# A change to a kernel

A Trainium2 kernel in Tile for eight cores. Each change is traced through the code before it is run; then its result is given, and at the end why.

## The inputs

From the reference program:

~~~python
D_MODEL = 1024
BATCH = 1
SEQ = 1024
DEPTH = 1
PLE_DIM = 256
EPS = 1e-6
GMLP_WIDTH = 1024
GMLP_GROUPS = 4
GMLP_GROUP_DIM = GMLP_WIDTH // GMLP_GROUPS
GMLP_CHUNK = 128
HGRN_HEADS = 8
HGRN_KEY_DIM = 128
HGRN_VAL_DIM = 128
HGRN_FORGET_WIDTH = HGRN_HEADS * HGRN_KEY_DIM
HGRN_WIDTH = HGRN_HEADS * HGRN_VAL_DIM
HGRN_CHUNK = 32
COL_SIZES = (GMLP_WIDTH, GMLP_WIDTH, GMLP_WIDTH, HGRN_FORGET_WIDTH, HGRN_FORGET_WIDTH, HGRN_WIDTH, HGRN_WIDTH, D_MODEL, D_MODEL)
IN_COLS = sum(COL_SIZES)
SPLIT_POINTS = tuple(int(c) for c in np.cumsum(COL_SIZES)[:-1])
kernel_name = "hybrid_gmlp_hgrn2_gated_block"
_first_inputs = setup_float32
_narrow_inputs = setup_float32
~~~

The reference program's inputs, by name, type and shape, before any split over the cores:

~~~text
x: bfloat16 [1, 1024, 1024]
p: bfloat16 [1, 1, 1024, 256]
w_in: bfloat16 [1, 1024, 9216]
gmlp_ln_g: bfloat16 [1, 1024]
gmlp_ln_b: bfloat16 [1, 1024]
gmlp_w_s: bfloat16 [1, 4, 128, 128]
gmlp_b_s: bfloat16 [1, 4, 128]
hgrn_lb_logits: bfloat16 [2, 1024]
hgrn_norm_g: bfloat16 [1, 8, 128]
w_branch_a: bfloat16 [1, 1024, 1024]
w_branch_b: bfloat16 [1, 1024, 1024]
w_out: bfloat16 [1, 1024, 1024]
g_pre: bfloat16 [1, 1024]
g_post: bfloat16 [1, 1024]
w_ple: bfloat16 [1, 256, 1024]
w_ple_gate: bfloat16 [1, 1024, 1024]
b_ple_gate: bfloat16 [1, 1024]
g_ple: bfloat16 [1, 1024]
~~~

## The kernel

This version passes the check below.

~~~python
from concourse import mybir, bass
import concourse.tile as tile
from concourse.libnrt import get_dma_mask_from_physical, logical_to_physical_core_id, PhysicalAddress
BF = mybir.dt.bfloat16
F16 = mybir.dt.float16
F32 = mybir.dt.float32
ACT = mybir.ActivationFunctionType
OP = mybir.AluOpType
AX = ("core_a", "core_b", "hbm")
EPS = 1e-6
FLOOR = 1e-4
POOL = mybir.EngineType.Pool
def input_shard_spec():
    return {
        "x": (None, AX, None),
        "gmlp_ln_g": (None, AX),
        "gmlp_ln_b": (None, AX),
        "gmlp_w_s": (None, ("core_a", "core_b"), None, None),
        "gmlp_b_s": (None, ("core_a", "core_b"), None),
        "hgrn_lb_logits": (None, AX),
        "hgrn_norm_g": (None, AX, None),
    }
def kernel(tc, ins, outs):
    nc = tc.nc
    out = outs[0]
    G = [list(range(8))]
    V, S, P, T, Y = nc.vector, nc.scalar, nc.gpsimd, nc.tensor, nc.sync
    x = ins["x"][0]
    win = ins["w_in"][0].rearrange("(k p) c -> p k c", p=128)
    with (
        tc.sbuf_pool(name="sb", bufs=1) as sb,
        tc.sbuf_pool(name="wk", bufs=2) as wk,
        tc.psum_pool(name="psA", bufs=1) as psA,
        tc.psum_pool(name="psB", bufs=4) as psB,
        tc.psum_pool(name="psC", bufs=3) as psC,
    ):
        def st(shape, dt=BF, name=None, tag=None):
            return sb.tile(shape, dt, name=name, tag=tag or name)
        def wt(shape, dt, name, tag):
            return wk.tile(shape, dt, name=name, tag=tag)
        def pa(shape, dt, name):
            return psA.tile(shape, dt, name=name, tag="a")
        def pb(shape, dt, name):
            return psB.tile(shape, dt, name=name, tag="b")
        def pc(shape, dt, name):
            return psC.tile(shape, dt, name=name, tag="c")
        hT = st([128, 8, 8, 128], BF, "hT")
        r_st = st([128, 8, 16], F32, "r_st")
        r_g = [st([128, 8, 2, 64], F16, f"r_g{w}") for w in range(2)]
        r_ya = [st([128, 8, 64], BF, f"r_ya{w}") for w in range(2)]
        r_ob = [st([128, 8, 64], BF, f"r_ob{w}") for w in range(2)]
        xo = st([128, 1024], BF, "xo")
        r_out = st([128, 8, 1024], BF, "r_out")
        coll = tc.collective(
            replica_groups=G,
            shared_outs=[hT[:], r_st[:], r_g[0][:], r_g[1][:], r_ya[0][:], r_ya[1][:], r_ob[0][:], r_ob[1][:], xo[:], r_out[:]],
            sems=17,
        )
        with coll as cc, tc.manual_schedule():
            xm = st([128, 1024], BF, "xm")
            Y.dma_start(out=xm[:, 0:512], in_=x[:, 0:512])
            S.dma_start(out=xm[:, 512:1024], in_=x[:, 512:1024])
            w = {}
            S.preload_act_table_set("exp_and_others")
            def load_w(name, col, width=128):
                w[name] = st([128, 8, width], BF, "w_" + name)
                Y.dma_start(out=w[name][:], in_=win[:, :, bass.ds(spid * width + col * 1024, width)])
            def cload(shape, src, name, dt=BF, eng=Y):
                t = st(shape, dt, name)
                eng.dma_start(out=t[:], in_=src)
                return t
            gpr = cload([8, 128], ins["g_pre"][0].rearrange("(k p) -> k p", p=128), "gpr", eng=S)
            lbl = cload([128, 2], ins["hgrn_lb_logits"].rearrange("a p -> p a"), "lbl", eng=S)
            zz = st([128, 512], BF, "zz")
            V.memset(zz[:].bitcast(F32), 0.0)
            def warm(widths):
                for n in widths:
                    wps = pc([128, 512], F32, "warm")
                    T.matmul(wps[:, 0:n], zz[:, 0:128], zz[:, 0:n], start=True, stop=True)
            warm([512] * 7)
            nh = st([128, 8], F32, "nh")
            P.memset(nh[:], -0.5)
            ident = st([128, 128], BF, "ident")
            P.memset(ident[:], 1.0)
            P.affine_select(out=ident[:], in_=ident[:], pattern=[[-1, 128]], compare_op=OP.is_equal,
                            fill=0.0, base=0, channel_multiplier=1)
            msk = st([128, 128], BF, "msk")
            P.memset(msk[:], 1.0)
            P.affine_select(out=msk[:], in_=msk[:], pattern=[[1, 128]], compare_op=OP.is_ge,
                            fill=0.0, base=0, channel_multiplier=-1)
            P.memset(msk[0:64, 64:128], 0.0)
            tril = st([128, 128], BF, "tril")
            P.memset(tril[:], 1.0)
            P.affine_select(out=tril[:], in_=tril[:], pattern=[[-1, 128]], compare_op=OP.is_ge,
                            fill=0.0, base=0, channel_multiplier=1)
            def rsq(ap):
                P.tensor_tensor(ap, ap, nh[0:ap.shape[0], 0:ap.shape[-1]], OP.pow)
            ones = st([128, 128], BF, "ones")
            V.memset(ones[:], 1.0)
            onesd = st([128, 128], BF, "onesd")
            V.memset(onesd[:], 1.0 / 128.0)
            ones32 = st([64, 128], F32, "ones32")
            V.memset(ones32[:], 1.0)
            spid = nc.sync.partition_id()
            load_w("f", 4)
            load_w("inp", 5)
            mine = st([128, 8, 128], BF, "mine")
            ssx = st([128, 6], F32, "ssx")
            junk = wt([128, 512], BF, "junk", "qt")
            junk2 = wt([128, 512], BF, "junk2", "za")
            tpg = pa([128, 8], BF, "tpg")
            T.transpose(tpg[:], gpr[:], ident[0:8, 0:8])
            warm([512] * 1)
            for n in range(2):
                c0 = n * 512
                S.activation(junk[:, n * 256:(n + 1) * 256], xm[:, c0:c0 + 256], ACT.Square, scale=1.0 / 32.0,
                             accum_out=ssx[:, n:n + 1])
                V.scalar_tensor_tensor(junk2[:, n * 256:(n + 1) * 256], xm[:, c0 + 256:c0 + 512], 1.0 / 1024.0,
                                       xm[:, c0 + 256:c0 + 512], OP.mult, OP.mult, accum_out=ssx[:, 2 + n:3 + n])
            V.scalar_tensor_tensor(ssx[:, 4:5], ssx[:, 0:1], EPS, ssx[:, 2:3], OP.add, OP.add)
            rx = st([128, 1], F32, "rx")
            V.scalar_tensor_tensor(rx[:], ssx[:, 1:2], ssx[:, 3:4], ssx[:, 4:5], OP.add, OP.add)
            rsq(rx[:])
            gpre = st([128, 8], F32, "gpre")
            V.tensor_copy(gpre[:], tpg[:])
            dgx = st([128, 128], BF, "dgx")
            V.tensor_scalar(dgx[:], ident[:], rx[:], None, OP.mult)
            for n in range(4):
                if n == 0:
                    tps = [pool_([128, 128], F32, "tp0") for pool_ in (pc, pb)]
                else:
                    tp = pc([128, 2, 128], F32, "tp")
                for k in range(2):
                    T.matmul(tps[k][:] if n == 0 else tp[:, k, :], xm[:, (n * 2 + k) * 128:(n * 2 + k + 1) * 128], dgx[:], start=True, stop=True)
                if n == 0:
                    S.activation(mine[:, 1, :], tps[1][:], ACT.Copy, scale=gpre[:, 1:2])
                    V.tensor_scalar(mine[:, 0, :], tps[0][:], gpre[:, 0:1], None, OP.mult)
                else:
                    V.tensor_tensor(mine[:, n * 2:n * 2 + 2, :], tp[:],
                                    gpre[:, n * 2:n * 2 + 2].unsqueeze(2).to_broadcast((128, 2, 128)), OP.mult)
                inc = cc.remote_dma_broadcast_einops(
                    hT[:, :, n * 2:n * 2 + 2, :].rearrange("p r k t -> p r (k t)"),
                    mine[:, n * 2:n * 2 + 2, :].rearrange("p k t -> p (k t)"),
                    remote_sem=cc.sems[11 + n], repeat="R p f -> S p R f")
            kalls = [st([128, 9, 512], BF, f"kall{hf}") for hf in range(2)]
            for ka in kalls:
                P.memset(ka[:, 1:8, :].rearrange("p i c -> p (i c)").bitcast(F32), 0.0)
            pid = nc.partition_id()
            for arm in tc.SwitchCoreId([POOL], n=128):
                me = arm.logical % 8
                base = arm.logical - me
                ph = [logical_to_physical_core_id(base + r, node_id_4=0, trn_type="TRN2") for r in range(8)]
                half = slice((me // 4) * 64, (me // 4) * 64 + 64)
                for i in range(2):
                    to = (me % 4) * 2 + i
                    ad = PhysicalAddress.from_phys(ph[to])
                    cc.remote_dma(xo[half, :], xm[i * 64:(i + 1) * 64, :], remote_sem=cc.sems[5], pid=ad.pnc,
                                  routing_id=ad.rid, dma_engine_mask=get_dma_mask_from_physical(ph[me], ph[to]))
                n_x = sum(bin(get_dma_mask_from_physical(ph[r], ph[me])).count("1") for r in (me // 2, 4 + me // 2))
                cc.wait_inc(cc.sems[5], n_x, acquire=[xo[:]])
            for n in range(4):
                cc.wait_inc(cc.sems[11 + n], inc, acquire=[hT[:, :, n * 2:n * 2 + 2, :]])
            warm([512] * 7)
            w["v"] = st([128, 8, 128], BF, "w_v")
            V.tensor_copy(w["v"][:, 0, 0:1], mine[:, 7, 0:1])
            Y.dma_start(out=w["v"][:], in_=win[:, :, bass.ds(spid * 128 + 1024, 128)])
            hg = cload([128, 1], ins["hgrn_norm_g"].rearrange("a h p -> p (a h)"), "hg")
            lng = cload([128, 1], ins["gmlp_ln_g"].rearrange("a p -> p a"), "lng")
            lnb_b = cload([128, 128], ins["gmlp_ln_b"][0:1, :].to_broadcast((128, 128)), "lnb_b")
            bs_b = cload([128, 128], ins["gmlp_b_s"][0, 0:1, :].to_broadcast((128, 128)), "bs_b")
            ws = cload([128, 128], ins["gmlp_w_s"][0, 0], "ws")
            load_w("u", 0)
            load_w("q", 3)
            load_w("zb", 6)
            load_w("za", 2)
            load_w("gate", 7, 256)
            po = st([128, 256], BF, "po")
            for wv in range(2):
                Y.dma_start(out=po[wv * 64:(wv + 1) * 64, :], in_=ins["p"][0, 0, bass.ds(spid * 64 + wv * 512, 64), :])
            gpostT = cload([128, 8], ins["g_post"][0].rearrange("(k p) -> p k", p=128), "gpostT")
            gpleT = cload([128, 8], ins["g_ple"][0].rearrange("(k p) -> p k", p=128), "gpleT")
            def wfull(name, kk_):
                src = ins[name][0]
                t = st([128, kk_, 1024], BF, name)
                for k in range(kk_):
                    Y.dma_start(out=t[:, k, :], in_=src[k * 128:(k + 1) * 128, :])
                return [t[:, k, :] for k in range(kk_)]
            wpl = wfull("w_ple", 2)
            wba = wfull("w_branch_a", 8)
            wbb = wfull("w_branch_b", 8)
            vbd = st([128, 8, 2, 128], BF, "vbd")
            V.memset(vbd[:].rearrange("p a b c -> p (a b c)").bitcast(F32), 0.0)
            d1 = st([128, 1024], F32, "d1")
            V.memset(d1[:], 0.0)
            ld = st([128, 8], F32, "ld")
            V.tensor_tensor(ld[:, 0:1], lbl[:, 0:1], lbl[:, 1:2], OP.subtract)
            S.activation(ld[:, 1:2], ld[:, 0:1], ACT.Tanh, scale=0.5)
            V.tensor_scalar(ld[:, 2:3], ld[:, 1:2], -0.25, 0.25, OP.mult, OP.add)
            V.tensor_scalar(ld[:, 3:4], ld[:, 1:2], 0.25, 0.75, OP.mult, OP.add)
            qs = 128.0 ** -0.5
            V.tensor_scalar(ld[:, 4:5], ld[:, 2:3], -qs, None, OP.mult)
            V.tensor_scalar(ld[:, 5:6], ld[:, 2:3], qs, None, OP.mult)
            Bc, Ac, nBs, Cs = ld[:, 2:3], ld[:, 3:4], ld[:, 4:5], ld[:, 5:6]
            def hs_(hf):
                return slice(hf * 512, (hf + 1) * 512)
            def hTw(k, hf):
                return hT[:, hf * 4:hf * 4 + 4, k, :]
            def proj_T(wt_, hf, mid=None, at=4):
                ps = pb([128, 512], F32, "pj")
                o3 = ps[:].rearrange("p (r t) -> p r t", r=4)
                for k in range(8):
                    if isinstance(mid, dict):
                        if k in mid:
                            mid[k]()
                    elif k == at and mid is not None:
                        mid()
                    T.matmul(o3, wt_[:, k, :], hTw(k, hf), start=(k == 0), stop=(k == 7))
                return ps
            def proj_tok(wt_, hf):
                ps = pb([128, 4, 128], F32, "pt")
                for i in range(4):
                    for k in range(8):
                        T.matmul(ps[:, i, :], hT[:, hf * 4 + i, k, :], wt_[:, k, :], start=(k == 0), stop=(k == 7))
                return ps
            kk = st([128, 1024], BF, "kk")
            Pc = st([128, 1024], F32, "Pc")
            iP = st([128, 1024], BF, "iP")
            CI = st([128, 128], F32, "CI")
            CE = st([128, 128], F32, "CE")
            cz = st([128, 128], F32, "cz")
            cd = st([128, 128], F32, "cd")
            V.memset(cd[:], 0.0)
            V.memset(CE[:].rearrange("p (c j) -> p c j", j=8)[:, :, 0:1], 1.0)
            vg = st([128, 8, 128], BF, "vg")
            s_st = st([128, 16], F32, "s_st")
            gu = st([128, 1024], BF, "gu")
            Sst = [st([128, 128], F32, "S0", tag="S0")]
            V.memset(Sst[0][:], 0.0)
            def f_kk(hf, th):
                S.activation(kk[:, hs_(hf)], th[:], ACT.Identity, scale=nBs, bias=Cs)
            def f_act(hf, ps):
                th = wt([128, 512], F32, "th", "th")
                S.activation(th[:], ps[:], ACT.Tanh, scale=0.5)
                return th
            def f_chain(hf, th):
                hs = hs_(hf)
                Fg = wt([128, 512], F32, "Fg", "Fg")
                if hf == 0:
                    V.tensor_scalar(Fg[:], th[:], Bc, Ac, OP.mult, OP.add)
                else:
                    S.activation(Fg[:], th[:], ACT.Identity, scale=Bc, bias=Ac)
                V.tensor_scalar(Fg[:], Fg[:], FLOOR, None, OP.max)
                f8 = Fg[:].rearrange("p (b r) -> p b r", r=8)
                d8 = d1[:, hs].rearrange("p (b r) -> p b r", r=8)
                V.tensor_copy(d8[:, :, 0:1], f8[:, :, 0:1])
                V.memset(f8[:, :, 0:1], 0.0)
                V.tensor_tensor_scan(Pc[:, hs], Fg[:], d1[:, hs], 0.0, OP.mult, OP.add)
            def c_ops():
                Bt = Pc[:].rearrange("p (b r) -> p b r", r=8)[:, :, 7]
                z8 = cz[:].rearrange("p (c j) -> p c j", j=8)
                c8 = cd[:].rearrange("p (c j) -> p c j", j=8)
                yield V.tensor_copy(cz[:], Bt)
                yield V.tensor_copy(c8[:, :, 0:1], z8[:, :, 0:1])
                yield V.memset(z8[:, :, 0:1], 0.0)
                yield V.tensor_tensor_scan(CI[:], cz[:], cd[:], 0.0, OP.mult, OP.add)
                yield V.tensor_copy(CE[:].rearrange("p (c j) -> p c j", j=8)[:, :, 1:8],
                                    CI[:].rearrange("p (c j) -> p c j", j=8)[:, :, 0:7])
            def inp_copy(hf, ps):
                S.copy(vbd[0:64, hf * 4:hf * 4 + 4, 0, :], ps[0:64, :, :])
                S.copy(vbd[64:128, hf * 4:hf * 4 + 4, 1, :], ps[64:128, :, :])
            def v_act(hf, ps):
                for i in range(4):
                    ii = hf * 4 + i
                    S.activation(vg[:, ii, :], ps[:, i, :], ACT.Gelu, accum_out=s_st[:, ii:ii + 1])
            def v_sq(hf):
                for i in range(4):
                    ii = hf * 4 + i
                    jk = wt([128, 128], BF, "jkv", "jkv")
                    V.scalar_tensor_tensor(jk[:], vg[:, ii, :], 1.0, vg[:, ii, :], OP.mult, OP.mult,
                                           accum_out=s_st[:, 8 + ii:9 + ii])
            q8 = st([128, 1024], BF, "q8")
            qp = st([128, 1024], BF, "qp")
            sc_sb = st([128, 1024], BF, "sc_sb")
            kT = st([128, 8, 128], BF, "kT")
            zb = st([128, 1024], BF, "zb")
            Sb = []
            def k_chain(hf, levels):
                hs = hs_(hf)
                ka = kalls[hf]
                B4 = Pc[:, hs].rearrange("p (c j r) -> p c j r", j=8, r=8)[:, :, :, 7]
                kb4 = ka[:, 0, :].rearrange("p (c j r) -> p c j r", j=8, r=8)
                for i in levels:
                    if i == 0:
                        V.tensor_tensor(ka[:, 0, :], iP[:, hs], kk[:, hs], OP.mult)
                        for j in range(1, 8):
                            cur = ka[:, j, :].rearrange("p (c j r) -> p c j r", j=8, r=8)
                            P.tensor_copy(cur[:, :, j, :], kb4[:, :, j, :])
                        continue
                    prev = ka[:, i - 1, :].rearrange("p (c j r) -> p c j r", j=8, r=8)
                    cur = ka[:, i, :].rearrange("p (c j r) -> p c j r", j=8, r=8)
                    V.tensor_tensor(cur[:, :, 0:i, :].rearrange("p c j r -> p c (j r)"),
                                    prev[:, :, 0:i, :].rearrange("p c j r -> p c (j r)"),
                                    B4[:, :, i - 1:i].to_broadcast((128, 8, 8 * i)), OP.mult)
            def h_kT(hf):
                tp = pa([128, 4, 128], BF, "tpk")
                for g in range(4):
                    T.transpose(tp[:, g, :], kalls[hf][:, 8, g * 128:(g + 1) * 128], ident[:])
                if hf == 0:
                    V.tensor_copy(kT[:, 0:4, :], tp[:])
                else:
                    S.copy(kT[:, 4:8, :], tp[:])
            def h_up(hf):
                ups = []
                for gp in range(2):
                    up = pc([128, 2, 256], F32, "up")
                    for g in range(2):
                        gg = hf * 4 + gp * 2 + g
                        T.matmul(up[:, g, :], kT[:, gg, :], vbd[:, gg, :, :], start=True, stop=True)
                    ups.append(up)
                return ups
            def h_state(hf, ups, c):
                ci = hf * 8 + c
                Sb.append(st([128, 128], BF, f"Sb{ci}", tag=f"Sb{ci % 8}"))
                S.copy(Sb[ci][:], Sst[ci][:])
                Sst.append(st([128, 128], F32, f"S{ci + 1}", tag=f"S{(ci + 1) % 4}"))
                V.scalar_tensor_tensor(Sst[ci + 1][:], Sst[ci][:], CI[:, ci * 8 + 7:ci * 8 + 8],
                                       ups[c // 4][:, (c // 2) % 2, (c % 2) * 128:(c % 2 + 1) * 128], OP.mult, OP.add)
            def h_q_act(hf, ps):
                qt = wt([128, 512], BF, "qt", "qt")
                S.activation(qt[:], ps[:], ACT.Silu)
                return qt
            def h_q(hf, qt):
                hs = hs_(hf)
                V.tensor_tensor(q8[:, hs], qt[:], Pc[:, hs], OP.mult)
                V.tensor_tensor(qp[:, hs].rearrange("p (b r) -> p b r", r=8),
                                q8[:, hs].rearrange("p (b r) -> p b r", r=8),
                                CE[:, hf * 64:(hf + 1) * 64].unsqueeze(2).to_broadcast((128, 64, 8)), OP.mult)
            def h_score(hf):
                sc = pc([128, 512], F32, "sc")
                for g in range(4):
                    t0 = g * 128
                    q4 = q8[:, hf * 512 + t0:hf * 512 + t0 + 128].rearrange("p (c j r) -> p c j r", j=8, r=8)
                    o4 = sc[:, t0:t0 + 128].rearrange("p (c j r) -> p c j r", j=8, r=8)
                    for i in range(8):
                        T.matmul(o4[:, :, i, :], kalls[hf][:, i, t0:t0 + 128], q4[:, :, i, :], start=True, stop=True)
                return sc
            def h_mask(hf, sc):
                V.tensor_tensor(sc_sb[:, hs_(hf)].rearrange("p (g t) -> p g t", t=128),
                                sc[:].rearrange("p (g t) -> p g t", t=128),
                                msk[:].unsqueeze(1).to_broadcast((128, 4, 128)), OP.mult)
            def h_out(hf):
                op = pc([128, 512], F32, "op")
                for g in range(4):
                    gg = hf * 4 + g
                    for c in range(2):
                        ci = gg * 2 + c
                        lc = g * 128 + c * 64
                        tt = slice(hf * 512 + lc, hf * 512 + lc + 64)
                        T.matmul(op[:, lc:lc + 64], vbd[:, gg, c, :], sc_sb[:, tt], start=True, stop=False)
                        T.matmul(op[:, lc:lc + 64], Sb[ci][:], qp[:, tt], start=False, stop=True)
                osq = wt([128, 512], BF, "osq", "sq")
                S.activation(osq[:], op[:], ACT.Square)
                return op, osq
            def h_ss(hf, osq):
                ss = pa([128, 4], F32, "ss")
                for g in range(4):
                    T.matmul(ss[:, g:g + 1], osq[:, g * 128:(g + 1) * 128], ones[:, 0:1], start=True, stop=True)
                return ss
            def h_rs4(ss):
                rs4 = wt([128, 4], F32, "rs4", "rs4")
                V.tensor_scalar(rs4[:], ss[:], 1.0 / 128, EPS, OP.mult, OP.add)
                rsq(rs4[:])
                return rs4
            def h_t1(hf, op):
                t1 = wt([128, 512], F32, "t1", "th")
                V.scalar_tensor_tensor(t1[:], op[:], hg[:], zb[:, hs_(hf)], OP.mult, OP.mult)
                return t1
            def h_dg(rs4):
                dg = wt([128, 512], BF, "dg", "dg")
                for g in range(4):
                    V.tensor_scalar(dg[:, g * 128:(g + 1) * 128], ident[:], rs4[:, g:g + 1], None, OP.mult)
                return dg
            def h_rs(dg):
                rs = pa([128, 512], F32, "rs")
                T.matmul(rs[:], ones[:], dg[:], start=True, stop=True)
                return rs
            def h_ob(hf, t1, rs):
                V.tensor_tensor(zb[:, hs_(hf)], t1[:], rs[:], OP.mult)
            def h_send(hf):
                return cc.remote_dma_broadcast_einops(r_ob[hf][:], zb[:, hs_(hf)].rearrange("p (s f) -> p s f", s=8),
                                                      remote_sem=cc.sems[1 + hf], rearrange="R p S f -> S p R f")
            tg_st = [st([128, 8, 2, 64], F16, f"tgs{wv}") for wv in range(2)]
            def gate_half(hf, i, mid=None, at=4):
                pg = proj_T(w["gate"][:, :, i * 128:(i + 1) * 128], hf, mid, at)
                S.activation(tg_st[hf][:, :, i, :], pg[:].rearrange("p (s f) -> p s f", f=64), ACT.Tanh, scale=0.5)
            def gate_send(hf):
                return cc.remote_dma_broadcast_einops(
                    r_g[hf][:].rearrange("p r i f -> p r (i f)"), tg_st[hf][:].rearrange("p s i f -> p s (i f)"),
                    remote_sem=cc.sems[(1, 3)[hf]], rearrange="R p S f -> S p R f")
            def gmlp_w():
                wm = st([128, 128], BF, "wm")
                P.tensor_tensor(wm[:], ws[:], tril[:], OP.mult)
                tpw = pa([128, 128], BF, "tpw")
                T.transpose(tpw[:], wm[:], ident[:])
                wT = st([128, 128], BF, "wT")
                S.copy(wT[:], tpw[:])
                return wT
            def gmlp_b(wT):
                bwp = pa([128, 128], F32, "bwp")
                T.matmul(bwp[:], lnb_b[:], wT[:], start=True, stop=False)
                T.matmul(bwp[:], onesd[:], bs_b[:], start=False, stop=True)
                bw = st([128, 128], F32, "bw")
                S.copy(bw[:], bwp[:])
                return bw
            mu = st([128, 8], F32, "mu")
            va = st([128, 8], F32, "va")
            nmr = st([128, 8], F32, "nmr")
            def gmlp_stats():
                lst = st([128, 16], F32, "lst")
                V.tensor_reduce(lst[:], r_st[:].rearrange("p r f -> p f r"), mybir.AxisListType.X, OP.add)
                V.tensor_scalar(mu[:], lst[:, 0:8], 1.0 / 1024, None, OP.mult)
                msq = st([128, 8], F32, "msq")
                V.tensor_tensor(msq[:], mu[:], mu[:], OP.mult)
                V.scalar_tensor_tensor(va[:], lst[:, 8:16], 1.0 / 1024, msq[:], OP.mult, OP.subtract)
                V.tensor_scalar(va[:], va[:], 0.0, EPS, OP.max, OP.add)
                rsq(va[:])
            def gmlp_vn(hf):
                for i in range(hf * 4, hf * 4 + 4):
                    if hf == 0:
                        V.tensor_scalar(vg[:, i, :], vg[:, i, :], mu[:, i:i + 1], va[:, i:i + 1], OP.subtract, OP.mult)
                        continue
                    S.activation(vg[:, i, :], vg[:, i, :], ACT.Identity, scale=va[:, i:i + 1], bias=nmr[:, i:i + 1])
            def za_act(hf, pz):
                za = wt([128, 512], BF, "za", "za")
                S.activation(za[:], pz[:], ACT.Silu)
                return za
            def za_mul(hf, za):
                V.tensor_tensor(gu[:, hs_(hf)], gu[:, hs_(hf)], za[:], OP.mult)
            def gmlp_mm(hf, wT):
                gp = pc([128, 4, 128], F32, "gp")
                for n in range(4):
                    T.matmul(gp[:, n, :], vg[:, hf * 4 + n, :], wT[:], start=True, stop=True)
                return gp
            def gmlp_out(hf, gp, bw):
                hs = hs_(hf)
                gt = wt([128, 4, 128], BF, "gt", "sq")
                V.scalar_tensor_tensor(gt[:], gp[:], lng[:], bw[:].unsqueeze(1).to_broadcast((128, 4, 128)), OP.mult, OP.add)
                V.tensor_tensor(gu[:, hs], gt[:].rearrange("p n t -> p (n t)"), gu[:, hs], OP.mult)
            def gmlp_send(hf):
                hs = hs_(hf)
                return cc.remote_dma_broadcast_einops(r_ya[hf][:], gu[:, hs].rearrange("p (s f) -> p s f", s=8),
                                                      remote_sem=cc.sems[1 + hf], rearrange="R p S f -> S p R f")
            xoT = st([128, 8, 128], BF, "xoT")
            pT = st([128, 2, 128], BF, "pT")
            dgp = st([128, 8, 128], BF, "dgp", tag="xm")
            def own_T():
                tpx = pa([128, 8, 128], BF, "tpx")
                for k in range(8):
                    T.transpose(tpx[:, k, :], xo[:, k * 128:(k + 1) * 128], ident[:])
                S.copy(xoT[:], tpx[:])
            def own_p():
                tpp = pa([128, 2, 128], BF, "tpp")
                for k in range(2):
                    T.transpose(tpp[:, k, :], po[:, k * 128:(k + 1) * 128], ident[:])
                S.copy(pT[:], tpp[:])
            fps = [pb([128, 512], F32, f"fps{hf}") for hf in range(2)]
            ip0 = pb([128, 4, 128], F32, "pt")
            for kp in range(4):
                for hf in range(2):
                    for k in (2 * kp, 2 * kp + 1):
                        T.matmul(fps[hf][:].rearrange("p (r t) -> p r t", r=4), w["f"][:, k, :], hTw(k, hf),
                                 start=(k == 0), stop=(k == 7))
                for i, k in [(i, k) for k_ in {0: (), 1: (0,), 2: (1,), 3: (2, 3)}[kp] for i in range(4) for k in (2 * k_, 2 * k_ + 1)]:
                        T.matmul(ip0[:, i, :], hT[:, i, k, :], w["inp"][:, k, :], start=(k == 0 and i == 0), stop=(k == 7 and i == 3))
            th0 = f_act(0, fps[0])
            th1 = f_act(1, fps[1])
            f_chain(0, th0)
            f_chain(1, th1)
            f_kk(0, th0)
            S.preload_act_table_set("natural_log_exp_and_others")
            def inv_P(hf):
                S.activation(d1[:, hs_(hf)], Pc[:, hs_(hf)], ACT.Ln)
                S.activation(iP[:, hs_(hf)], d1[:, hs_(hf)], ACT.Exp, scale=-1.0)
            inv_P(0)
            ip1 = proj_tok(w["inp"], 1)
            inp_copy(0, ip0)
            inv_P(1)
            inp_copy(1, ip1)
            f_kk(1, th1)
            S.preload_act_table_set("gelu_and_others")
            fill = c_ops()
            for lv in range(9):
                k_chain(0, range(lv, lv + 1))
                next(fill, None)
            v0 = proj_tok(w["v"], 0)
            v1 = proj_tok(w["v"], 1)
            u0 = proj_T(w["u"], 0)
            box = {}
            def mid_up0():
                box["up0"] = h_up(0)
            u1 = proj_T(w["u"], 1, {2: lambda: h_kT(0), 7: mid_up0})
            ups0 = box["up0"]
            v_act(0, v0)
            v_act(1, v1)
            S.activation(gu[:, 0:512], u0[:], ACT.Gelu)
            S.activation(gu[:, 512:1024], u1[:], ACT.Gelu)
            S.preload_act_table_set("silu_and_others")
            k_chain(1, range(0, 4))
            pq0 = proj_T(w["q"], 0)
            for c in range(2):
                h_state(0, ups0, c)
                k_chain(1, range(4 + c, 5 + c))
            qt0 = h_q_act(0, pq0)
            for c in range(2, 4):
                h_state(0, ups0, c)
                k_chain(1, range(4 + c, 5 + c))
            h_q(0, qt0)
            def mid_w():
                box["wT"] = gmlp_w()
            def mid_b():
                box["bw"] = gmlp_b(box["wT"])
            pq1 = proj_T(w["q"], 1, {2: mid_w, 6: mid_b})
            wT, bw = box["wT"], box["bw"]
            for c in range(4, 8):
                h_state(0, ups0, c)
            sc0 = h_score(0)
            k_chain(1, range(8, 9))
            qt1 = h_q_act(1, pq1)
            h_mask(0, sc0)
            pz0 = proj_T(w["zb"], 0)
            S.activation(zb[:, 0:512], pz0[:], ACT.Silu)
            h_q(1, qt1)
            own_T()
            op0, osq0 = h_out(0)
            v_sq(0)
            v_sq(1)
            inc_st = cc.remote_dma_broadcast_einops(r_st[:], s_st[:], remote_sem=cc.sems[0], repeat="R p f -> S p R f")
            def mid_ss0():
                box["ss0"] = h_ss(0, osq0)
            pz1 = proj_T(w["zb"], 1, {3: lambda: h_kT(1), 7: mid_ss0})
            t10 = h_t1(0, op0)
            rs40 = h_rs4(box["ss0"])
            S.activation(zb[:, 512:1024], pz1[:], ACT.Silu)
            ups1 = h_up(1)
            sc1 = h_score(1)
            for c in range(0, 3):
                h_state(1, ups1, c)
            dg0 = h_dg(rs40)
            def mid_rs0():
                box["rs0"] = h_rs(dg0)
            pza0 = proj_T(w["za"], 0, mid_rs0)
            h_state(1, ups1, 3)
            h_mask(1, sc1)
            h_state(1, ups1, 4)
            h_ob(0, t10, box["rs0"])
            inc_ob = h_send(0)
            for c in range(5, 8):
                h_state(1, ups1, c)
            cc.wait_inc(cc.sems[0], inc_st, acquire=[r_st[:]])
            gmlp_stats()
            za0 = za_act(0, pza0)
            pza1 = proj_T(w["za"], 1)
            op1, osq1 = h_out(1)
            za1 = za_act(1, pza1)
            t11 = h_t1(1, op1)
            za_mul(0, za0)
            def mid_ss1():
                box["ss1"] = h_ss(1, osq1)
            def mid_rs1():
                box["rs1"] = h_rs(dg1)
            gate_half(0, 0, mid_ss1)
            rs41 = h_rs4(box["ss1"])
            V.scalar_tensor_tensor(nmr[:], mu[:], -1.0, va[:], OP.mult, OP.mult)
            gmlp_vn(0)
            dg1 = h_dg(rs41)
            gmlp_vn(1)
            gate_half(0, 1)
            gp0 = gmlp_mm(0, wT)
            inc_g = gate_send(0)
            gmlp_out(0, gp0, bw)
            inc_ya = gmlp_send(0)
            gate_half(1, 0, mid_rs1, 2)
            gp1 = gmlp_mm(1, wT)
            h_ob(1, t11, box["rs1"])
            inc_ob = h_send(1)
            za_mul(1, za1)
            gmlp_out(1, gp1, bw)
            inc_ya = gmlp_send(1)
            gate_half(1, 1, own_p, 4)
            inc_g = gate_send(1)
            for j in range(8):
                P.tensor_scalar(dgp[:, j, :], ident[:], gpleT[:, j:j + 1], None, OP.mult)
            cc.wait_inc(cc.sems[1], inc_ob + inc_ya + inc_g, acquire=[r_ob[0][:], r_ya[0][:], r_g[0][:]])
            cc.wait_inc(cc.sems[2], inc_ob + inc_ya, acquire=[r_ob[1][:], r_ya[1][:]])
            cc.wait_inc(cc.sems[3], inc_g, acquire=[r_g[1][:]])
            wo = []
            for k, n in enumerate(("f", "inp", "v", "u", "q", "zb", "za", "gate")):
                wo.append(st([128, 1024], BF, f"wo{k}", tag="w_" + n))
                Y.dma_start(out=wo[k][:], in_=ins["w_out"][0, k * 128:(k + 1) * 128, :])
            bpg = st([128, 1024], BF, "bpg", tag="kk")
            Y.dma_start(out=bpg[:], in_=ins["b_ple_gate"][0:1, :].to_broadcast((128, 1024)))
            wg_t = st([128, 8, 8, 128], BF, "wg", tag="hT")
            wg = [wg_t[:, k, :, :].rearrange("p a b -> p (a b)") for k in range(8)]
            for k in range(8):
                Y.dma_start(out=wg[k], in_=ins["w_ple_gate"][0, k * 128:(k + 1) * 128, :])
            def mm64(ps, wt_, rhs, js, bias=None):
                for j in js:
                    o = ps[:, j % ps.shape[1], :]
                    if bias is not None:
                        T.matmul(o, bias[:, j * 128:(j + 1) * 128], onesd[:, 0:64], start=True, stop=False)
                    for k in range(8):
                        T.matmul(o, wt_[k][:, j * 128:(j + 1) * 128], rhs[:, k, :],
                                 start=(k == 0 and bias is None), stop=(k == 7))
            J = range(8)
            sqh = st([128, 4, 64], BF, "sqh")
            def p64(name):
                return pb([128, 8, 64], F32, name)
            def h64(name):
                return [pb([128, 4, 64], F32, f"{name}{h}") for h in range(2)]
            def g16(wv):
                return r_g[wv][:].rearrange("p r i f -> p (r i) f")
            HJ = (slice(0, 4), slice(4, 8))
            def jr(h):
                return range(h * 4, h * 4 + 4)
            def stage_a1(wv):
                pya = p64("pya")
                mm64(pya, wba, r_ya[wv], J)
                ma = wt([128, 8, 64], BF, "ma", "qt")
                V.scalar_tensor_tensor(ma[:], g16(wv)[:, 0:8, :], 1.0, pya[:], OP.add, OP.mult)
                return ma
            def a2_tiles():
                return (h64("pyb"), wt([128, 8, 64], BF, "mb", "za"), wt([128, 8, 64], BF, "mg", "dg"))
            def a2_post(wv, ma, tiles, h, mid=None):
                pyb, mb, mg = tiles
                js = HJ[h]
                V.scalar_tensor_tensor(mb[:, js, :], g16(wv)[:, 8 + h * 4:12 + h * 4, :], 1.0, pyb[h][:], OP.add, OP.mult)
                if mid is not None:
                    mid()
                V.tensor_tensor(mg[:, js, :], ma[:, js, :], mb[:, js, :], OP.add)
            def b_tiles():
                return wt([128, 8, 64], BF, "sq", "sq"), wt([128, 8, 64], F32, "og", "Fg")
            def b_sq(t, pout, h):
                js = HJ[h]
                S.activation(t[0][:, js, :], pout[h][:], ACT.Square, scale=0.5 / 32.0)
            def b_og(t, pout, h):
                V.tensor_tensor(t[1][:, HJ[h], :], pout[h][:], gpostT[:, HJ[h]].unsqueeze(2).to_broadcast((128, 4, 64)), OP.mult)
            def ssum(sq, n, js=range(8), ss=None):
                if ss is None:
                    ss = pa([64, 1], F32, "ss" + n)
                for j in js:
                    T.matmul(ss[:], sq[:, j, :], ones[:, 0:1], start=(j == 0), stop=(j == sq.shape[1] - 1))
                return ss
            def b_r(wv, ss):
                rr = wt([64, 1], F32, "rr", "rr")
                V.tensor_scalar(rr[:], ss[:], 4.0, 4.0 * EPS, OP.mult, OP.add)
                rsq(rr[:])
                return rr
            def b_d(rr):
                d64 = wt([64, 64], F32, "d64", "d64")
                V.tensor_scalar(d64[:], ident[0:64, 0:64], rr[:], None, OP.mult)
                return d64
            def b_R(d64):
                R = pa([128, 64], F32, "R")
                T.matmul(R[:], ones32[:], d64[:], start=True, stop=True)
                return R
            def b_x1(wv, og, R, parts=(slice(0, 8),), mid=None):
                ogb = wt([128, 8, 64], BF, "ogb", "sq")
                x1T = wt([128, 8, 64], BF, "x1T", "x1T")
                for js in parts:
                    V.tensor_tensor(ogb[:, js, :], og[:, js, :],
                                    R[:].unsqueeze(1).to_broadcast((128, js.stop - js.start, 64)), OP.mult)
                    if mid is not None and js.stop == 8:
                        mid()
                    V.tensor_tensor(x1T[:, js, :], ogb[:, js, :], xoT[:, js, wv * 64:(wv + 1) * 64], OP.add)
                return x1T
            def c_tiles():
                return (wt([128, 8, 64], BF, "tg", "tg"), wt([128, 8, 64], BF, "eg", "eg"), wt([128, 8, 64], BF, "sq2", "sq"))
            QJ = (slice(0, 4), slice(4, 6), slice(6, 8))
            def c_tanh(t, pg, h, J_=HJ):
                S.activation(t[0][:, J_[h], :], pg[h][:], ACT.Tanh, scale=0.5)
            def c_eg(wv, t, h, J_=HJ):
                js = J_[h]
                V.scalar_tensor_tensor(t[1][:, js, :], t[0][:, js, :], 1.0, eh[:, js, wv * 64:(wv + 1) * 64], OP.add, OP.mult)
            def c_sq(t, h, J_=HJ):
                S.activation(t[2][:, J_[h], :], t[1][:, J_[h], :], ACT.Square, scale=1.0 / 32.0)
            def c_px(x1T, pools):
                pxs = []
                for n in range(2):
                    px = pools[n]([64, 4, 128], F32, "px")
                    for j in range(4):
                        T.matmul(px[:, j, :], x1T[:, n * 4 + j, :], ident[:], start=True, stop=True)
                    pxs.append(px)
                return pxs
            def c_x1k(pxs, x1k, ns):
                for n in ns:
                    S.copy(x1k[:, n * 512:(n + 1) * 512], pxs[n][:].rearrange("p j c -> p (j c)"))
            def c_pe(eg, pool, ns=(0, 1)):
                pes = []
                for n in ns:
                    pe = pool([64, 4, 128], F32, "pe")
                    for j in range(4):
                        T.matmul(pe[:, j, :], eg[:, n * 4 + j, :], dgp[:, n * 4 + j, :], start=True, stop=True)
                    pes.append(pe)
                return pes
            def c_r(ss):
                r2 = wt([64, 1], F32, "r2", "r2")
                V.tensor_scalar(r2[:], ss[:], EPS, None, OP.add)
                rsq(r2[:])
                return r2
            CP = ((0, 256, 512, 768, 1024), (0, 256, 512, 768, 1024))
            SP_ = ((4, 6, 7, 8), (9, 10, 15, 16))
            def c_fo(wv, pes, r2, x1k, ns):
                fo = r_out[wv * 64:(wv + 1) * 64, 0, :]
                wd = 256
                for n in ns:
                    c0 = n * wd
                    V.scalar_tensor_tensor(fo[:, c0:c0 + wd],
                                           pes[c0 // 512][:].rearrange("p j c -> p (j c)")[:, c0 % 512:c0 % 512 + wd], r2[:],
                                           x1k[:, c0:c0 + wd], OP.mult, OP.add)
                return fo
            def gather(wv, fo):
                for arm in tc.SwitchCoreId([POOL], n=128):
                    me = arm.logical % 8
                    base = arm.logical - me
                    ph = [logical_to_physical_core_id(base + r, node_id_4=0, trn_type="TRN2") for r in range(8)]
                    pa0 = PhysicalAddress.from_phys(ph[0])
                    mask = get_dma_mask_from_physical(ph[me], ph[0])
                    n = sum(bin(get_dma_mask_from_physical(ph[r], ph[0])).count("1") for r in range(1, 8))
                    sem = [cc.sems[i] for i in SP_[wv]]
                    for c0 in range(0, 1024 if me else 0, 256):
                        cs = slice(c0, c0 + 256)
                        h = min(c0 // 256, len(sem) - 1)
                        cc.remote_dma(r_out[wv * 64:(wv + 1) * 64, me, cs], fo[:, cs], remote_sem=sem[h],
                                      pid=pa0.pnc, routing_id=pa0.rid, dma_engine_mask=mask)
                    if me == 0:
                        for h in range(len(sem)):
                            cs = slice(CP[wv][h], CP[wv][h + 1])
                            cc.wait_inc(sem[h], n * (CP[wv][h + 1] - CP[wv][h]) // 256, acquire=[r_out[wv * 64:(wv + 1) * 64, 1:8, cs]])
            def store(wv):
                dst = out[0, wv * 512:(wv + 1) * 512, :].rearrange("(r p) d -> p r d", p=64)
                for h in range(len(SP_[wv])):
                    cs = slice(CP[wv][h], CP[wv][h + 1])
                    r0 = 1 if wv == 1 and h < 3 else 0
                    Y.dma_start(out=dst[:, r0:, cs], in_=r_out[wv * 64:(wv + 1) * 64, r0:, cs])
            eh = st([128, 8, 128], BF, "eh")
            def e_proj(ns):
                for n in ns:
                    ep = pc([128, 4, 128], F32, "ep")
                    for j in range(4):
                        c0 = (n * 4 + j) * 128
                        for k in range(2):
                            T.matmul(ep[:, j, :], wpl[k][:, c0:c0 + 128], pT[:, k, :], start=(k == 0), stop=(k == 1))
                    S.activation(eh[:, n * 4:n * 4 + 4, :], ep[:], ACT.Copy, scale=0.5)
            ma0 = stage_a1(0)
            tx = (p64("pyb0"), wt([128, 8, 64], BF, "mb", "za"), wt([128, 8, 64], BF, "mg", "dg"))
            mm64(tx[0], wbb, r_ob[0], J)
            V.scalar_tensor_tensor(tx[1][:], g16(0)[:, 8:16, :], 1.0, tx[0][:], OP.add, OP.mult)
            V.tensor_tensor(tx[2][:], ma0[:], tx[1][:], OP.add)
            mg0 = tx[2]
            ma1 = stage_a1(1)
            po0 = h64("po0")
            tb0 = b_tiles()
            for h in range(2):
                mm64(po0[h], wo, mg0, jr(h))
                b_sq(tb0, po0, h)
                b_og(tb0, po0, h)
            ta = a2_tiles()
            P.tensor_tensor(sqh[:], tb0[0][:, 0:4, :], tb0[0][:, 4:8, :], OP.add)
            mm64(ta[0][0], wbb, r_ob[1], jr(0))
            a2_post(1, ma1, ta, 0)
            mm64(ta[0][1], wbb, r_ob[1], range(4, 6))
            ss0 = ssum(sqh, "0", range(4))
            rr0 = b_r(0, ss0)
            mm64(ta[0][1], wbb, r_ob[1], range(6, 8))
            box["d"] = None
            a2_post(1, ma1, ta, 1, lambda: box.update(d=b_d(rr0)))
            d640 = box["d"]
            mg1 = ta[2]
            e_proj((0,))
            e_proj((1,))
            po1 = h64("po1")
            tb1 = b_tiles()
            R0 = b_R(d640)
            x1T0 = b_x1(0, tb0[1], R0)
            mm64(po1[0], wo, mg1, range(0, 4))
            b_sq(tb1, po1, 0)
            b_og(tb1, po1, 0)
            mm64(po1[1], wo, mg1, jr(1))
            b_sq(tb1, po1, 1)
            b_og(tb1, po1, 1)
            pg0 = h64("pg0")
            tc0 = c_tiles()
            mm64(pg0[0], wg, x1T0, range(0, 2), bias=bpg)
            ss1 = ssum(tb1[0], "1")
            pxs0 = c_px(x1T0, (pc, pc))
            d641 = b_d(b_r(1, ss1))
            mm64(pg0[0], wg, x1T0, range(2, 4), bias=bpg)
            x1k0 = wt([64, 1024], BF, "x1k", "x1k")
            c_x1k(pxs0, x1k0, (0,))
            c_tanh(tc0, pg0, 0)
            mm64(pg0[1], wg, x1T0, range(4, 6), bias=bpg)
            R1 = b_R(d641)
            c_eg(0, tc0, 0)
            mm64(pg0[1], wg, x1T0, range(6, 8), bias=bpg)
            c_sq(tc0, 0)
            c_x1k(pxs0, x1k0, (1,))
            c_tanh(tc0, pg0, 1)
            x1T1 = b_x1(1, tb1[1], R1, HJ, lambda: c_eg(0, tc0, 1))
            c_sq(tc0, 1)
            pg1 = [pb([128, 4, 64], F32, "pg10"), pb([128, 2, 64], F32, "pg11"), pb([128, 2, 64], F32, "pg12")]
            tc1 = c_tiles()
            for j in range(4):
                T.matmul(pg1[0][:, j, :], bpg[:, j * 128:(j + 1) * 128], onesd[:, 0:64], start=(j == 0), stop=False)
            for kh in range(2):
                for j in range(4):
                    for k in range(kh * 4, kh * 4 + 4):
                        T.matmul(pg1[0][:, j, :], wg[k][:, j * 128:(j + 1) * 128], x1T1[:, k, :],
                                 start=False, stop=(k == 7 and j == 3))
                    if kh == 1 and j == 0:
                        s20 = ssum(tc0[2], "20")
                        r20 = c_r(s20)
                        pes0 = c_pe(tc0[1], pc)
            c_tanh(tc1, pg1, 0, QJ)
            fo0 = c_fo(0, pes0, r20, x1k0, (0,))
            c_eg(1, tc1, 0, QJ)
            c_sq(tc1, 0, QJ)
            c_fo(0, pes0, r20, x1k0, (1,))
            mm64(pg1[1], wg, x1T1, range(4, 6), bias=bpg)
            c_tanh(tc1, pg1, 1, QJ)
            mm64(pg1[2], wg, x1T1, range(6, 8), bias=bpg)
            c_eg(1, tc1, 1, QJ)
            c_tanh(tc1, pg1, 2, QJ)
            c_sq(tc1, 1, QJ)
            c_fo(0, pes0, r20, x1k0, (2,))
            c_eg(1, tc1, 2, QJ)
            c_fo(0, pes0, r20, x1k0, (3,))
            c_sq(tc1, 2, QJ)
            pxs1 = c_px(x1T1, (pc, pb))
            gather(0, fo0)
            with tc.If(pid == 0):
                store(0)
            pes1 = c_pe(tc1[1], pb, (0,))
            s21 = ssum(tc1[2], "21")
            pes1 += c_pe(tc1[1], pb, (1,))
            r21 = c_r(s21)
            x1k1 = wt([64, 1024], BF, "x1k", "x1k")
            c_x1k(pxs1, x1k1, range(2))
            fo1 = c_fo(1, pes1, r21, x1k1, range(4))
            gather(1, fo1)
            with tc.If(pid == 0):
                S.dma_start(out=out[0, 512:576, 0:768], in_=r_out[64:128, 0, 0:768])
                store(1)
~~~

## The check

Each version is built for the chip and then run in the instruction-level simulator with its race detector on. The run must end, and the outputs must be finite and agree with the reference within bounds. A version can fail by a data race, a semaphore race, a deadlock, NaN or inf, wrong values, a read of memory that it has not written, or a refusal by the build. The simulator fills memory that was never written with NaN and refuses most reads of bytes that still belong to an earlier tile. Tile gives a tile its slot at its first write; tiles of one tag take their slots in the order in which the code first writes them, while other ready work may be reordered; a deadlock over slots is found when the kernel is built.

## Change 1, to the kernel above

~~~diff
--- before.py
+++ after.py
@@ -669,9 +669,9 @@
                 for js in parts:
                     V.tensor_tensor(ogb[:, js, :], og[:, js, :],
                                     R[:].unsqueeze(1).to_broadcast((128, js.stop - js.start, 64)), OP.mult)
-                    if mid is not None and js.stop == 8:
+                    V.tensor_tensor(x1T[:, js, :], ogb[:, js, :], xoT[:, js, wv * 64:(wv + 1) * 64], OP.add)
+                    if mid is not None and js.stop == 4:
                         mid()
-                    V.tensor_tensor(x1T[:, js, :], ogb[:, js, :], xoT[:, js, wv * 64:(wv + 1) * 64], OP.add)
                 return x1T
             def c_tiles():
                 return (wt([128, 8, 64], BF, "tg", "tg"), wt([128, 8, 64], BF, "eg", "eg"), wt([128, 8, 64], BF, "sq2", "sq"))
@@ -796,16 +796,14 @@
             d641 = b_d(b_r(1, ss1))
             mm64(pg0[0], wg, x1T0, range(2, 4), bias=bpg)
             x1k0 = wt([64, 1024], BF, "x1k", "x1k")
-            c_x1k(pxs0, x1k0, (0,))
+            c_x1k(pxs0, x1k0, (0, 1))
             c_tanh(tc0, pg0, 0)
-            mm64(pg0[1], wg, x1T0, range(4, 6), bias=bpg)
             R1 = b_R(d641)
-            c_eg(0, tc0, 0)
-            mm64(pg0[1], wg, x1T0, range(6, 8), bias=bpg)
+            mm64(pg0[1], wg, x1T0, range(4, 8), bias=bpg)
+            x1T1 = b_x1(1, tb1[1], R1, HJ, lambda: c_eg(0, tc0, 0))
+            c_eg(0, tc0, 1)
             c_sq(tc0, 0)
-            c_x1k(pxs0, x1k0, (1,))
             c_tanh(tc0, pg0, 1)
-            x1T1 = b_x1(1, tb1[1], R1, HJ, lambda: c_eg(0, tc0, 1))
             c_sq(tc0, 1)
             pg1 = [pb([128, 4, 64], F32, "pg10"), pb([128, 2, 64], F32, "pg11"), pb([128, 2, 64], F32, "pg12")]
             tc1 = c_tiles()
@@ -816,16 +814,16 @@
                     for k in range(kh * 4, kh * 4 + 4):
                         T.matmul(pg1[0][:, j, :], wg[k][:, j * 128:(j + 1) * 128], x1T1[:, k, :],
                                  start=False, stop=(k == 7 and j == 3))
-                    if kh == 1 and j == 0:
-                        s20 = ssum(tc0[2], "20")
-                        r20 = c_r(s20)
-                        pes0 = c_pe(tc0[1], pc)
             c_tanh(tc1, pg1, 0, QJ)
+            mm64(pg1[1], wg, x1T1, range(4, 5), bias=bpg)
+            s20 = ssum(tc0[2], "20")
+            r20 = c_r(s20)
+            pes0 = c_pe(tc0[1], pc)
             fo0 = c_fo(0, pes0, r20, x1k0, (0,))
             c_eg(1, tc1, 0, QJ)
             c_sq(tc1, 0, QJ)
             c_fo(0, pes0, r20, x1k0, (1,))
-            mm64(pg1[1], wg, x1T1, range(4, 6), bias=bpg)
+            mm64(pg1[1], wg, x1T1, range(5, 6), bias=bpg)
             c_tanh(tc1, pg1, 1, QJ)
             mm64(pg1[2], wg, x1T1, range(6, 8), bias=bpg)
             c_eg(1, tc1, 1, QJ)
~~~

### Trace

**Step 1. Hunks.**
- Hunk 1: `b_x1` now does `x1T` add before `mid()`, and `mid()` fires on `js.stop == 4` instead of 8. Touches `ogb` (tag "sq"), `x1T`, `R` (PSUM tag "a").
- Hunk 2: both `c_x1k` copies come first; `mm64(pg0[1], ...)` becomes one call over `range(4, 8)` after `b_R`; `b_x1` for wave 1 moves up with `c_eg(0, tc0, 0)` as its `mid`; `c_eg(0, tc0, 1)` now stands alone, ahead of `c_sq(tc0, 0)` and `c_tanh(tc0, pg0, 1)`.
- Hunk 3: `s20`, `r20`, `pes0` leave the `pg1[0]` loop and come after `c_tanh(tc1, pg1, 0, QJ)` and one column block of `pg1[1]`; the rest of `pg1[1]` is `range(5, 6)`. Touches PSUM tags "a", "b", "c".

**Step 2. Hunk 1: does `mid` still run, and once per call?** The wave 0 call is `b_x1(0, tb0[1], R0)` with `parts=(slice(0, 8),)` and `mid=None`, so the new condition never matters there. The wave 1 call passes `HJ = (slice(0, 4), slice(4, 8))`. On the first trip `js.stop` is 4: `ogb[:, 0:4]` is written, `x1T[:, 0:4]` is written from it, then `mid()` runs. On the second trip `js.stop` is 8: `ogb[:, 4:8]`, `x1T[:, 4:8]`, no `mid`. Each `x1T` add follows the `ogb` write it reads. The operand shapes are unchanged, (128, 4, 64) each. `xoT` was filled by `own_T` long before. This hunk alone is sound.

**Step 3. The lambda `c_eg(0, tc0, 0)`: are its inputs written?** `c_eg` computes `t[1][:, js, :]` from `t[0][:, js, :]` and `eh[:, js, 0:64]`, with `js = HJ[0] = 0:4`. The writer of `tg[:, 0:4, :]` is `c_tanh(tc0, pg0, 0)`, which stands two statements before `R1 = b_R(d641)` and so before `b_x1`. `eh[:, 0:4]` comes from `e_proj((0,))`. The source `pg0[0]` was completed by `range(0, 2)` and `range(2, 4)`. All three exist before this read.

**Step 4. The stand-alone `c_eg(0, tc0, 1)`: who writes its input?** Here `js = HJ[1] = 4:8`, and the instruction is
`V.scalar_tensor_tensor(t[1][:, js, :], t[0][:, js, :], 1.0, eh[:, js, ...], OP.add, OP.mult)`,
so it reads `tg[:, 4:8, :]` of `tc0`. Statements that write `tc0[0]`:
- `c_tanh(tc0, pg0, 0)` writes `J_[0] = 0:4` only.
- `c_tanh(tc0, pg0, 1)` writes `4:8`.

In the changed code the sequence is `x1T1 = b_x1(...)`, `c_eg(0, tc0, 1)`, `c_sq(tc0, 0)`, `c_tanh(tc0, pg0, 1)`, `c_sq(tc0, 1)`. The writer of `4:8` follows the reader by two statements. In the earlier code the lambda carrying `c_eg(0, tc0, 1)` ran after `c_tanh(tc0, pg0, 1)`, so that order has been reversed.

Could the dependency tracking put the tanh first anyway? Dependencies follow the order in which the code traces accesses. A read followed by a write of the same bytes yields a write-after-read edge, which holds the tanh behind the read. No schedule can therefore supply the value.

**Step 5. What do those bytes hold?** `tg` is `wt([128, 8, 64], BF, "tg", "tg")` in pool `wk` with two slots. `c_tiles()` is called for `tc0` and then `tc1`; tag "tg" appears nowhere else in the printed code, the staged gates being named `tgs0` and `tgs1` in `sb`. `tc0` takes its slot at the write of `0:4`, and it is the first tile of that tag. The half `4:8`, 4 × 64 × 2 = 512 bytes per partition, has had no writer under this name or tag. So the read is of memory never written, which the simulator holds as NaN.

If it is let through, `eg[:, 4:8, :]` = (NaN + 1) × `eh` is NaN. `c_sq(tc0, 1)` then gives NaN in `sq2`, `ssum(tc0[2], "20")` gives NaN in every row, and `r20`, `pes0` and `fo0` follow. No later statement rewrites `eg[:, 4:8]` for `tc0`.

**Step 6. Does the build stop earlier, by a slot deadlock?** Tag "sq": first writes now run `tb0` `sq`, `ogb` of wave 0, `tb1` `sq`, `ogb` of wave 1, `sq2` of `tc0`, `sq2` of `tc1`. Wave 1's `ogb` takes wave 0's slot, whose reader was the `x1T0` add. `sq2` of `tc0` takes the `tb1` slot, last read by `ssum(tb1[0], "1")`, which is before `R1`. `sq2` of `tc1` takes wave 1's `ogb`, read by then. Each release precedes the claim.

Tag "a" has one bank: `ss1` is read by `b_r`, then `R1` is written, its readers are the two `ogb` multiplies, then `s20`. Nothing between those needs a later tile of the tag.

Tag "c" has three banks: `ep`, `ep`, `px`, `px`, `pe`, `pe`. The second `pe` takes the slot of `px` 0, freed by the first `c_x1k` copy, which is earlier in ScalarE's queue than before. No cycle appears.

Tag "b" has four: `po1` ×2, `pg0` ×2, then `pg10` and `pg11` on the `po1` slots and `pg12` on `pg0[0]`, released by `c_tanh(tc0, pg0, 0)`. That also closes.

**Step 7. Split of `pg1[1]`: does an open group lose its sum?** `mm64(pg1[1], ..., range(4, 5))` uses `j % 2 = 0`: bias with `start=True`, then k = 0..7 ending with `stop=True`. `range(5, 6)` uses column block 1 with its own start. The Trainium skill's PSUM page says a first matmul clears the written bits of the whole bank and not the data, so block 0, already finished, keeps its values. The `s20` and `pes0` matmuls in between go to other tags and banks. `range(4, 8)` on `pg0[1]` covers the same four blocks, one group after another.

**Step 8. Moved `s20`, `r20`, `pes0`.** `ssum(tc0[2], "20")` follows both `c_sq(tc0, ·)` calls; `c_fo(0, pes0, r20, ...)` follows all three. Names exist before use, and `x1k0` is fully copied by then. The order is right here, but the data carry the fault of step 5.

**Step 9. Forecast.** One fault is certain on every schedule: `c_eg(0, tc0, 1)` reads `tg[:, 4:8, :]` before `c_tanh(tc0, pg0, 1)` writes it. Nothing found in the slots or banks stops the build earlier. The first thing met should be the read of never-written memory; NaN in `eg` and the outputs is its consequence, and is the alternative name if the check reports only the values.

Verdict before the run: it reads memory that it has not written, or goes out of bounds (chance of passing: 2 in 100).

### Result

The version read memory that it had not written, or went out of bounds.

~~~text
concourse.bass_interp.WorkerFailure: Worker process crashed during simulation: 1 (exit code 1), 2 (exit code 1), 3 (exit code 1), 4 (exit code 1), 5 (exit code 1), 7 (exit code 1), 8 (exit code 1)
Worker 1 raised RuntimeError: Attempt to read data for sbuf tensor tg_1881 (id: 171) accessed memory that's uninitialized
(The other workers' errors are in this exception's `raised`, and on stderr.)
~~~

## Trying a fix

Steps 4 and 5 found this: worker 1's tg_1881 (id: 171) is the "tg" tile of tc0, whose half 4:8 is unwritten when c_eg(0, tc0, 1) reads it. The repair puts that read after c_tanh(tc0, pg0, 1) and before c_sq(tc0, 1); the other c_eg calls already follow their tanh.

~~~diff
--- before.py
+++ after.py
@@ -802,7 +802,7 @@
             mm64(pg0[1], wg, x1T0, range(4, 8), bias=bpg)
             x1T1 = b_x1(1, tb1[1], R1, HJ, lambda: c_eg(0, tc0, 0))
-            c_eg(0, tc0, 1)
             c_sq(tc0, 0)
             c_tanh(tc0, pg0, 1)
+            c_eg(0, tc0, 1)
             c_sq(tc0, 1)
             pg1 = [pb([128, 4, 64], F32, "pg10"), pb([128, 2, 64], F32, "pg11"), pb([128, 2, 64], F32, "pg12")]
~~~

Both halves of tg are then written before they are read, and eg 4:8 is written before c_sq(tc0, 1) and pes0 read it. No tile, bank or first write is added. Tag "sq" still goes ogb, then sq2 of tc0, then sq2 of tc1, on two slots whose earlier readers precede each claim. The remaining risk is a hidden fault in the moved s20 and pes0 or in the split pg1[1]; steps 6 to 8 found none, so it weighs little. Chance of passing: 94 in 100.

The patched version passed the check.

The run confirms that the one moved call ends the uninitialized read and that the hunks, as patched, agree with the reference in the simulator; the patched version was not run on a chip. The patch cures the fault. It gives up only the early place of `c_eg(0, tc0, 1)`, which had no valid input there, and the code shows no second place to mend. No run tested a hunk alone.

## Why change 1 failed

The rule that decides the case comes from the code and Tile's tracking: dependencies follow the traced order, so a tanh traced after the read waits for it as a write-after-read and cannot feed it.

In the passing kernel `c_eg(0, tc0, 1)` was the `mid` of a `b_x1` called after `c_tanh(tc0, pg0, 1)`; that order protected it.

A chip would be harmed too (not run): the multiply would take leftover SBUF bytes, spoiling `eg`, `r20` and wave 0's output.

The trace in hindsight. The forecast was right. Steps 4 and 5 decided it.

Step 3 is false in "two statements before `R1 = b_R(d641)`": `c_tanh(tc0, pg0, 0)` is the statement immediately before.

Step 6 is false in "the first `c_x1k` copy, which is earlier in ScalarE's queue than before": the copy of `px` 0 stood ahead of `c_tanh(tc0, pg0, 0)` in both versions; only the `px` 1 copy moved earlier.

Neither touches the finding. The build going through settles step 6's slot doubt for the failing version. The patched version's pass agrees with steps 2, 7 and 8 in the simulator.

To carry over. When a change moves or splits half-tile calls such as `c_tanh` and `c_eg`, match each half's reader to the writer of the same index range in traced order. A write to the other half, or one traced later, does not supply it.
